# A change to a kernel

A Trainium2 kernel in raw Bass. Each change is traced through the code before it is run; then its result is given, and at the end why.

## The inputs

From the reference program:

~~~python
D_MODEL = 1024
BATCH = 1
SEQ = 1024
DEPTH = 1
HEAD_DIM = 64
ATT_GROUPS = ((128, 1), (512, 4), (2048, 16))
HEADS_PER_GROUP = 4
N_ATT_HEADS = HEADS_PER_GROUP * len(ATT_GROUPS)
ATT_WIDTH = N_ATT_HEADS * HEAD_DIM
ATT_MERGED = HEADS_PER_GROUP * HEAD_DIM
BLK = 128
POOL_WINDOWS = (2, 4, 8, 16)
POOL_GROUP_WIDTH = 3 * D_MODEL // 16
POOL_WIDTH = POOL_GROUP_WIDTH * len(POOL_WINDOWS)
D_FF = 4 * D_MODEL
N_IN = 3 * ATT_WIDTH + POOL_WIDTH + 2 * D_MODEL
NORM_EPS = 1e-6
ALIBI_MAX_BIAS = 8.0
GRID_W = 64
N_ATT_HEADS_2 = 8
ATT_HEAD_DIM = 64
D_ATT = N_ATT_HEADS_2 * ATT_HEAD_DIM
WIN_H_MAX = 8
WIN_W = 16
Q_BLOCK_W = 16
KV_BLOCK_W = Q_BLOCK_W + WIN_W
N_COL_BLOCKS = GRID_W // Q_BLOCK_W
D_REC = D_MODEL
N_REC_BLOCKS = 16
REC_BLOCK = D_REC // N_REC_BLOCKS
CONV_W = 4
LRU_C = 8.0
N_DIR = 2
D_FF_2 = 4 * D_MODEL
EPS = 1e-6
D_IN = 3 * D_ATT + 2 * D_REC + 2 * D_MODEL
SPLITS = [int(v) for v in np.cumsum([D_ATT, D_ATT, D_ATT, D_REC, D_REC, D_MODEL])]
def setup_inputs(seed=0):
    out = dict(first_inputs(seed))
    for name, value in second_inputs(seed + 1).items():
        if name != "x":
            out[name + "_2"] = value
    return out
def setup_inputs(seed=0):
    import zlib
    import numpy as np
    out = dict(_drawn_inputs(seed))
    spreads = {}
    factors = {'norm_mix_g': 4.162, 'norm_mlp_g': 3.072, 'rpb_2': 64.0, 'b_rg_a_2': 8.0, 'b_rg_i_2': 8.0}
    for name, (base, spread) in spreads.items():
        noise = np.random.default_rng([zlib.crc32(name.encode()), seed]).standard_normal(out[name].shape)
        drawn = base * np.exp(spread * noise) if base else spread * noise
        out[name] = __import__('jax').numpy.asarray(drawn.astype(out[name].dtype))
    for name, factor in factors.items():
        out[name] = (out[name] * factor).astype(out[name].dtype)
    return out
~~~

## The kernel

This version passes the check below. Parts that the changes do not touch are left out, as marked.

~~~python
from contextlib import ExitStack
import numpy as np
import concourse.bass as bass
from concourse import mybir
F32 = mybir.dt.float32
FR = mybir.dt.float32r
ALU = mybir.AluOpType
ACT = mybir.ActivationFunctionType
AXX = mybir.AxisListType.X
P = 128
S = 1024
D = 1024
KT = D // P
HC = 512
EPS = 1e-6
KB = 1024
# ... lines 17 to 28 left out
REC_ORDER = (0, 1, 6, 2, 3, 4, 5, 7)
# ... lines 30 to 58 left out
STAGES = {}
# ... lines 60 to 64 left out
    STAGES[_name] = Stage(_u, _t, _a, _d)
# ... lines 66 to 74 left out
def build(nc, xT, wstream, wff1, wff2, vecs, consts, mask2, bias2, outT, x2, hres, hff):
    ctx = ExitStack()
    with ctx:
# ... lines 78 to 87 left out
        a_hi = at("a_hi", [P, KT, S], A0, FR)
# ... lines 89 to 91 left out
        res = at("res", [P, KT, S], G0)
        zt = at("zt", [P, 2, S], Z0)
        w_raw = at("w_raw", [P, 2, S], W0)
        w_hi = at("w_hi", [P, 2, S], W0 + 8 * KB, FR)
        w_lo = at("w_lo", [P, 2, S], W0 + 16 * KB, FR)
# ... lines 97 to 113 left out
        mres = at("mres", [P, KT, S], B0)
# ... lines 115 to 137 left out
        rec = at("rec", [P, KT, S], B0)
        R0 = B0 + 32 * KB
        uh = at("uh", [P, S], R0, FR)
        ul = at("ul", [P, S], R0 + 4 * KB, FR)
        th = at("th", [P, 4, S], R0 + 8 * KB)
        uc = at("uc", [P, 2, S], R0 + 24 * KB)
        URW = S + 8
        y_in = at("y_in", [P, 2, S], Z0)
        tm = at("tm", [P, 2, S], T0 + 4 * URW)
        gt = at("gt", [P, S], T0 + 4 * URW + 8 * KB)
        r_hi = at("r_hi", [P, KT, S], R0, FR)
        r_lo = at("r_lo", [P, KT, S], B0, FR)
# ... lines 150 to 191 left out
        ones = const("ones", [P, 128])
        mhalf = const("mhalf", [P, 8])
        tick = const("tick", [P, 1])
        warm = const("warm", [P, 1])
# ... lines 196 to 214 left out
        pa = ctx.enter_context(nc.psum_tensor("pa", [P, 4, HC], F32))
# ... lines 216 to 226 left out
        def sem(name):
            if name not in sems:
                sems[name] = ctx.enter_context(nc.semaphore(name))
            return sems[name]
        s_w = [sem("s_w0"), sem("s_w1")]
        s_whi, s_wlo = sem("s_whi"), sem("s_wlo")
        s_mm, s_outA, s_outD = sem("s_mm"), sem("s_outA"), sem("s_outD")
# ... lines 234 to 256 left out
        PHI_STEPS = {10: 0, 18: 1, 26: 2, 34: 3, 43: 4, 47: 5}
        PLO_STEPS = {11: 0, 19: 1, 27: 2, 35: 3, 45: 4, 49: 5}
        block = ctx.enter_context(nc.Block())
        def load_unit(sp, u, slot, first=False):
# ... lines 261 to 276 stand in the diff
            wofs = kk * P if wofs is None else wofs
            mm = None
            for n, (w, x) in enumerate(((w_hi, xh), (w_hi, xl), (w_lo, xh))):
                for c in range(2):
                    mm = nc.tensor.matmul(out[0:m, c], w[0:kp, slot, wofs:wofs + m],
                                          x[0:kp, k, c * HC:(c + 1) * HC],
                                          start=first and n == 0, stop=last and n == 2)
            return mm
        def unit8(pe, u, slot, t, xh, xl, m=P, kp=P, nk=KT):
            pe.wait_ge(s_wlo, u + 1)
            mm = None
            for k in range(nk):
                mm = product(slot, pair(t), xh, xl, k, k == 0, k == nk - 1, m=m, kp=kp)
            mm.then_inc(s_mm, 1)
        @block.sync
        def _(sp):
            sp.dma_start(vec[:], vecs).then_inc(sem("s_vec"), 16)
            load_unit(sp, 0, 0, True)
            for k in range(KT):
                sp.dma_start(res[:, k], xT[k * P:(k + 1) * P]).then_inc(sem(f"s_big{k}"), 16)
# ... lines 297 to 302 left out
            def out_stage(b, src):
# ... lines 304 to 306 left out
                for n in range(KT + 2):
                    if n >= 2:
                        sp.wait_ge(s_outD, st.d + n - 1)
# ... lines 310 to 322 left out
                    else:
                        sp.wait_ge(s_wlo, st.u + n + 1)
                        sp.dma_start(w_raw[:, n % 2], wff1[q, :, 0, n % 2]).then_inc(sem("s_pw0"), 16)
# ... lines 326 to 443 left out
        NP_ = {1: N_PAIR1, 2: N_PAIR2}
# ... lines 445 to 462 left out
        def _(pool):
            nc.gpsimd.memset(ones[:], 1.0).then_inc(sem("s_pc"), 1)
# ... lines 465 to 468 left out
            def norm_lo():
                for k in range(1, KT, 2):
                    pool.wait_ge(sem("s_nh"), k + 1)
                    nc.gpsimd.tensor_tensor(a_lo[:, k], normed(k), a_hi[:, k].bitcast(F32),
                                            ALU.subtract).then_inc(sem("s_nlo"), 1)
# ... lines 474 to 483 left out
            def windows(t):
# ... lines 485 to 487 left out
                for lv in range(LEVELS[t]):
                    dst, src, shift = win[:, lv % 2], win[:, 1 - lv % 2], 1 << lv
                    pool.wait_ge(sem("s_win"), nwin[0])
                    if lv == 0:
                        nc.gpsimd.tensor_tensor(dst[:, PADL + 1:], z[:, 1:], z[:, 0:S - 1], ALU.add
                                                ).then_inc(sem("s_win"), 1)
                        ins = nc.gpsimd.tensor_tensor(dst[:, PADL:PADL + 1], z[:, 0:1], dst[:, PADL - 1:PADL], ALU.add)
# ... lines 495 to 500 left out
                    else:
                        ins = nc.gpsimd.tensor_tensor(dst[:, PADL:], src[:, PADL:], src[:, PADL - shift:SP_ - shift],
# ... lines 503 to 507 left out
            for m in range(N_ATT1):
# ... lines 509 to 519 left out
                pool.wait_ge(s_outA, STAGES["att1"].a + m + 1)
# ... lines 521 to 528 left out
            for j in range(N_PAIR2 * UNITS_PER_PAIR):
# ... lines 530 to 533 left out
                if idx in (0, 4, 12):
                    pool.wait_ge(sem(f"s_braw{o}"), 16 * (p + 1))
                if j >= 4:
                    pool.wait_ge(sem("s_add2"), j - 3)
# ... lines 538 to 556 stand in the diff
            def square(n, k, src=None):
                if k == 0:
                    if n:
                        act.wait_ge(sem("s_stat"), n)
                elif k >= 3:
                    act.wait_ge(sem("s_sqs"), 7 * n + k - 2)
                nc.scalar.activation(sqsum[:] if k == 0 else sq[:, k % 2], res[:, k] if src is None else src,
                                     ACT.Square).then_inc(sem("s_sq"), 1)
            def copy_rb(n):
                act.wait_ge(sem("s_bc"), SPREADS[n])
                nc.scalar.activation(rb[:], pa[:, 2:4].rearrange("p c n -> p (c n)"), ACT.Copy
                                     ).then_inc(sem("s_rb"), 1)
            def norm_hi():
                for k in range(KT):
                    act.wait_ge(sem("s_nd"), k + 1)
                    nc.scalar.activation(a_hi[:, k], normed(k), ACT.Copy).then_inc(sem("s_nh"), 1)
            def attention(b):
                st = STAGES[f"att{b}"]
# ... lines 575 to 578 left out
                npair = NP_[b]
# ... lines 580 to 583 left out
                def unit_out(m):
                    which, p = unit_of(b, m)
                    t = st.t + m
                    act.wait_ge(s_mm, t + 1)
                    if which == "z":
                        nc.scalar.activation(zf[:, p], pair_flat(t), ACT.Copy).then_inc(s_outA, 1)
                        return
                    if which == "ga":
                        if p == 0:
                            act.wait_ge(s_S, UNITS_PER_PAIR * (npair - 1))
                        nc.scalar.activation(ga_t[p][:], pair_flat(t), ACT.Copy).then_inc(s_outA, 1)
                        return
                    if which == "extra":
                        e = p
                        if e == EXTRA:
                            act.wait_ge(s_pv, nt)
                            nc.scalar.activation(zt[:, 0], pair_flat(t), ACT.Tanh, scale=0.5,
                                                 bias=hb[:, 4 + e:5 + e]).then_inc(s_outA, 1)
                            return
                        if e == 0:
                            act.wait_ge(s_vt, VB[b] * npair)
                        if e == 2:
                            act.wait_ge(s_S, UNITS_PER_PAIR * (npair - 1))
                        nc.scalar.activation((tg01 if e < 2 else tg23)[:, e % 2], pair_flat(t), ACT.Tanh, scale=0.5,
                                             bias=hb[:, 4 + e:5 + e]).then_inc(s_outA, 1)
# ... lines 609 to 616 left out
                    if b == 1:
# ... lines 618 to 621 left out
                        nc.scalar.activation(dst, src, ACT.Copy, scale=0.125 if which == 1 else 1.0).then_inc(s_outA, 1)
# ... lines 623 to 625 left out
                    if which == 0:
# ... lines 627 to 630 left out
                        last.then_inc(s_outA, 1)
# ... lines 632 to 725 left out
            def pool_hi(t):
                act.wait_ge(sem("s_pooled"), t + 1)
                nc.scalar.activation(phi[t][:], zf[:, t], ACT.Copy).then_inc(sem("s_phi"), 1)
            def a2_hi(p):
                act.wait_ge(sem("s_oev2"), 2 * (p + 1))
                nc.scalar.activation(att2_hi[:, p], o2[:, p % 2], ACT.Copy).then_inc(sem("s_ahi"), 1)
            act.wait_ge(sem("s_vec"), 16)
            nc.scalar.activation(hb[:, 0:4], V("b_in", 0, 4), ACT.Copy, scale=0.125).then_inc(sem("s_hb"), 1)
            nc.scalar.activation(hb[:, 4:20], V("b_in", 28, 16), ACT.Copy, scale=0.5).then_inc(sem("s_hb"), 1)
            nc.scalar.activation(hb[:, 44:76], V("b_rg", 0, 32), ACT.Copy, scale=0.5).then_inc(sem("s_hb"), 1)
# ... lines 736 to 738 left out
            nc.scalar.activation(cl[:, 1], cl[:, 0], ACT.Exp, scale=-1.0).then_inc(sem("s_hb"), 1)
            for k in range(KT):
                act.wait_ge(sem(f"s_big{k}"), 16)
                nc.scalar.activation(a_hi[:, k], res[:, k], ACT.Copy, scale=V("g_mix", k)).then_inc(sem("s_xh"), 1)
# ... lines 743 to 747 left out
            def row_out(n):
# ... lines 749 to 756 left out
                nc.scalar.activation(dst, src, ACT.Copy).then_inc(sem("s_rowc"), 1)
            def unit_split(u):
                split_hi(act, u, u % 2, u // 2, T_END[u - 2])
            def mixed_hi(i):
                act.wait_ge(s_mm, T_END[U_MIX1 if i >= 3 else U_MIX0])
                nc.scalar.activation(phi[i][:], mixed_out(i), ACT.Copy, scale=V("p_scale", i)).then_inc(sem("s_pmhi"), 1)
            def tanh(x, gate):
                act.wait_ge(sem("s_gate"), gate)
                nc.scalar.activation(x, x, ACT.Tanh, scale=0.5).then_inc(sem("s_tanh"), 1)
# ... lines 766 to 768 left out
            for g in range(3):
                nc.scalar.activation(mrow[g][:], mrow[g][:], ACT.Exp, scale=-1.0).then_inc(sem("s_rowe"), 1)
            for n in range(3):
                act.wait_ge(sem("s_scaled"), N_ATT1 - 2 + n)
                nc.scalar.activation(ga_t[n][:], ga_t[n][:], ACT.Tanh, scale=0.5).then_inc(sem("s_tanh"), 1)
            def att_hi(a):
                act.wait_ge(sem("s_mgd"), 2 * (a + 1))
                nc.scalar.activation(att1_hi[:, a], og[:, a], ACT.Copy).then_inc(sem("s_ahi"), 1)
# ... lines 777 to 795 left out
            unit_split(U_GP + 1)
            for n in range(KT):
                unit_split(U_GP + 2 * n + 2)
# ... lines 799 to 815 stand in the diff
                def opnd_hi(o, k, src):
                    nc.scalar.activation(opnd[o][0][:, k], src, ACT.Copy).then_inc(sem("s_xh"), 1)
                def bw_out(m):
                    act.wait_ge(s_outD, st.d + m + 1)
                    nc.scalar.activation(bw[:, m], zt[:, m % 2], ACT.Copy, scale=V(gain, m)).then_inc(sem("s_bw"), 1)
# ... lines 821 to 832 left out
                for m in range(KT):
                    if m < KT - 2:
                        split_hi(act, st.u + m + 2, m % 2, (st.u + m + 2) // 2, st.t + m + 1)
                    elif m == KT - 1:
                        act.wait_ge(s_mm, st.t + m + 1)
# ... lines 838 to 877 left out
            def ff_evict(b, i, n):
# ... lines 879 to 883 left out
                if n == 0:
# ... lines 885 to 887 left out
                    nc.scalar.activation(f_p1, bank(i % 2, 0), ACT.Copy).then_inc(sem("s_pcp"), 1)
                if n == 1:
# ... lines 890 to 892 left out
                    nc.scalar.activation(f_p5, bank(i % 2, 2), ACT.Copy).then_inc(sem("s_pcp"), 1)
# ... lines 894 to 921 left out
            def mlp(b):
# ... lines 923 to 970 left out
                for e in range(N2):
# ... lines 972 to 984 left out
                    if e == 35:
                        act.wait_ge(sem("s_kst"), N2 * q + e - 3)
                        nc.scalar.activation(k_p[:], pa[:], ACT.Copy).then_inc(sem("s_kcp"), 1)
# ... lines 988 to 992 left out
                def norm_squares(p):
# ... lines 994 to 998 left out
                    if b == 1:
# ... lines 1000 to 1003 left out
                        nc.scalar.activation(sqsum_g[:] if p == 0 else sq_g[:], res[:, m], ACT.Square,
                                             scale=V("g_fin", m)).then_inc(sem("s_sqg"), 1)
# ... lines 1006 to 1029 left out
            st = STAGES["gatt"]
            with act.Fori(0, KT - 5) as n:
                for o in range(2):
                    t1 = st.t + 2 * n + o + 1
                    split_hi(act, st.u + 2 * n + o + 2, (st.u + o) % 2, (st.u + o + 2) // 2 + n, t1)
                    if o == 0:
                        act.wait_ge(s_outA, st.a + n)
                        act.wait_ge(s_outD, st.d + n)
                        nc.scalar.activation(gate_b[:], hb[:, bass.ds(9 + n, 1)], ACT.Copy).then_inc(sem("s_gb"), 1)
                        act.wait_ge(sem("s_gb"), n + 1)
                        act.wait_ge(s_mm, t1)
                        nc.scalar.activation(zt[:, 0], pair_flat(st.t), ACT.Tanh, scale=0.5, bias=gate_b[:]
                                             ).then_inc(s_outA, 1)
            st = STAGES["rec"]
            s_thr = sem("s_thr")
            def u_out(c, u, t):
                act.wait_ge(s_mm, t + 1)
# ... lines 1047 to 1057 stand in the diff
                nc.scalar.activation(y_in[:, c % 2], pair_flat(t), ACT.Identity, bias=V("b_in", 20 + c)
                                     ).then_inc(s_outA, 1)
            def u_split(c):
                act.wait_ge(sem("s_conv"), c + 1)
                if c:
                    act.wait_ge(s_mm, gate_t(c - 1) + 4)
                nc.scalar.activation(uh[:], uc[:, c % 2], ACT.Copy).then_inc(sem("s_uh"), 1)
            def gate_t(c):
                return st.t + 3 + 6 * c
            def gate_out(c, u):
# ... lines 1068 to 1075 stand in the diff
                if c:
                    act.wait_ge(sem("s_rec"), c)
                nc.scalar.activation(gt[:], y_in[:, c % 2], ACT.Square).then_inc(sem("s_gsq"), 1)
                for d in range(2):
                    act.wait_ge(s_outA, st.a + (t - st.t) + 2 * d + 1)
# ... lines 1081 to 1096 stand in the diff
                y_out(c, st.u + 1 + 3 * c, st.t + 1 + 6 * c)
                u_split(c)
                if c < KT - 1:
                    u_out(c + 1, st.u + 2 + 3 * c, st.t + 2 + 6 * c)
                else:
                    split_hi(act, st.u + 25, (st.u + 23) % 2, (st.u + 25) // 2, st.t + 45)
                    act.wait_ge(sem("s_gelu"), KT - 1)
                    nc.scalar.activation(zt[:, 0], pair_flat(st.t + 44), ACT.Tanh, scale=0.5, bias=hb[:, 12:13]
                                         ).then_inc(s_outA, 1)
                gate_out(c, st.u + 3 + 3 * c)
# ... lines 1107 to 1113 stand in the diff
            split_hi(act, st.u + 2, st.u % 2, (st.u + 2) // 2, st.t + 1)
            act.wait_ge(sem("s_gelu"), KT)
            nc.scalar.activation(zt[:, 1], pair_flat(st.t), ACT.Tanh, scale=0.5, bias=hb[:, 13:14]).then_inc(s_outA, 1)
            for n in range(3, KT):
                rec_hi(n, REC_ORDER[n])
            with act.Fori(0, KT // 2 - 1) as i:
                for o in range(4):
                    split_hi(act, st.u + 4 * i + o + 3, (st.u + o + 1) % 2, (st.u + o + 3) // 2 + 2 * i,
                             st.t + 4 * i + o + 2)
                    if o >= 2:
                        n = 2 * i + o
                        act.wait_ge(s_outA, st.a + n - 1)
                        nc.scalar.activation(gate_b[:], hb[:, bass.ds(12 + n, 1)], ACT.Copy).then_inc(sem("s_gb"), 1)
                        act.wait_ge(sem("s_gb"), n + KT - 6)
# ... lines 1128 to 1135 stand in the diff
        def _(dve):
            def add_square(n, k):
                if k == 0:
                    return
# ... lines 1140 to 1147 left out
            def rms(n):
                dve.wait_ge(sem("s_stat"), n + 1)
                nc.vector.tensor_scalar(ms[:], pa[:, 0, 0:8], 1.0 / D, EPS, ALU.mult, ALU.add).then_inc(sem("s_ms"), 1)
# ... lines 1151 to 1156 left out
            def scale_tiles(n, gain, inplace=None):
                dve.wait_ge(sem("s_bc"), SPREADS[n] - (n == 2))
                bc = pa[:, 2:4].rearrange("p c n -> p (c n)")
                def lo(k):
                    dve.wait_ge(sem("s_nh"), k + 1)
                    nc.vector.tensor_tensor(a_lo[:, k], normed(k), a_hi[:, k].bitcast(F32),
                                            ALU.subtract).then_inc(sem("s_nle"), 1)
# ... lines 1164 to 1201 left out
            def attention(b):
# ... lines 1203 to 1206 left out
                npair = NP_[b]
# ... lines 1208 to 1242 left out
                ns = npair * STEPS_PER_PAIR
                for s in range(ns + 2):
# ... lines 1245 to 1252 left out
                    if b == 1 and s + 1 in PHI_STEPS:
                        pooled(PHI_STEPS[s + 1])
                    if b == 1 and s in PLO_STEPS:
                        pool_lo(PLO_STEPS[s])
# ... lines 1257 to 1264 stand in the diff
                dve.wait_ge(sem("s_ahi"), p + 3)
                nc.vector.tensor_tensor(att2_lo[:, p], o2[:, p % 2], att2_hi[:, p].bitcast(F32),
                                        ALU.subtract).then_inc(sem("s_alo"), 1)
            chain = sem("s_chain")
            nch = [0]
            def link(ins):
                nch[0] += 1
                ins.then_inc(chain, 1)
                dve.wait_ge(chain, nch[0])
            def softplus():
                dve.wait_ge(sem("s_vec"), 16)
                dve.wait_ge(sem("s_hb"), 5)
                link(nc.vector.tensor_tensor(gg[:], V("g_fin", 0, 8), V("g_ln1", 0, 8), ALU.mult))
                link(nc.vector.tensor_scalar(cl[:, 2], cl[:, 1], 2.0, None, ALU.add))
                link(nc.vector.reciprocal(cl[:, 3], cl[:, 2]))
                link(nc.vector.tensor_tensor(cl[:, 1], cl[:, 1], cl[:, 3], ALU.mult))
                link(nc.vector.tensor_tensor(cl[:, 2], cl[:, 1], cl[:, 1], ALU.mult))
# ... lines 1282 to 1307 left out
            def gate(x, t):
                dve.wait_ge(s_mm, t + 1)
# ... lines 1310 to 1323 left out
            def att_product(n, t):
                dve.wait_ge(sem("s_tanh"), n + 1)
                dve.wait_ge(s_mm, t + 1)
# ... lines 1327 to 1330 left out
            def merged_lo(b, k):
                dve.wait_ge(sem("s_mhi"), KT * (b - 1) + k + 1)
                nc.vector.scalar_tensor_tensor(out=a_lo[:, k], in0=(mres if b == 1 else res)[:, k], scalar=0.5,
                                               in1=a_hi[:, k].bitcast(F32), op0=ALU.mult, op1=ALU.subtract
                                               ).then_inc(sem("s_msplit"), 1)
# ... lines 1336 to 1338 left out
            for g in range(3):
                nc.vector.tensor_tensor(mrow[g][:], mrow[g][:], mmin[:], ALU.subtract).then_inc(sem("s_rowd"), 1)
# ... lines 1341 to 1343 left out
            for g in range(3):
                dve.wait_ge(sem("s_rowe"), g + 1)
                ins = nc.vector.tensor_tensor(lrow[:, g], lrow[:, g], mrow[g][:], ALU.mult)
# ... lines 1347 to 1369 left out
            for a in range(2):
                dve.wait_ge(sem("s_ahi"), a + 1)
                nc.vector.tensor_tensor(att1_lo[:, a], og[:, a], att1_hi[:, a].bitcast(F32),
                                        ALU.subtract).then_inc(sem("s_alo"), 1)
# ... lines 1374 to 1388 left out
            for n in range(KT):
# ... lines 1390 to 1394 left out
                else:
                    dve.wait_ge(sem("s_mrg"), n - 1)
# ... lines 1397 to 1399 left out
                else:
                    for k in range(KT - 1):
                        merged_lo(1, k)
                dve.wait_ge(s_mm, t + 2)
# ... lines 1404 to 1406 left out
                dve.wait_ge(sem("s_prod"), KT + n + 1)
                nc.vector.tensor_tensor(mres[:, n], mres[:, n], g, ALU.add).then_inc(sem("s_mrg"), 1)
            merged_lo(1, KT - 1)
# ... lines 1410 to 1418 stand in the diff
                    dve.wait_ge(sem("s_xh"), x_count(b, o, k))
                    nc.vector.tensor_tensor(opnd[o][1][:, k], src, opnd[o][0][:, k].bitcast(F32), ALU.subtract
                                            ).then_inc(sem("s_xl"), 1)
                def splits(m):
                    if m < 4:
                        opnd_lo(B11, m, bw[:, m, 0:HC])
                        dve.wait_ge(sem("s_xl"), x_count(b, B11, m))
                        nc.vector.tensor_tensor(bw[:, m, 0:HC], bw[:, m, HC:S], bw[:, m, 0:HC], ALU.subtract
# ... lines 1427 to 1433 left out
                    nc.vector.tensor_tensor(bw[:, k, 0:HC], bw[:, m, HC:S], bw[:, k, 0:HC], ALU.subtract
# ... lines 1435 to 1443 left out
                for m in range(KT):
                    if m < KT - 2:
                        split_lo(dve, st.u + m + 2, m % 2, st.t + m + 1)
                    dve.wait_ge(s_mm, st.t + m + 1)
                    dve.wait_ge(sem(f"s_xr{m % 2}"), 16 * (4 * (b - 1) + m // 2 + 1))
                    nc.vector.tensor_tensor(zt[:, m % 2], pair_flat(st.t + m), zt[:, m % 2], ALU.add
                                            ).then_inc(s_outD, 1)
# ... lines 1451 to 1473 left out
            def ff_lo(b, i, n):
# ... lines 1475 to 1477 left out
                if n == 6:
                    nc.vector.scalar_tensor_tensor(out=lo[:], in0=raw_of(i, n), scalar=-1.0, in1=hi[:].bitcast(F32),
                                                   op0=ALU.mult, op1=ALU.subtract).then_inc(sem("s_olo"), 1)
# ... lines 1481 to 1483 left out
            def ff_sum(b, i, second):
# ... lines 1485 to 1489 left out
                if second:
                    nc.vector.tensor_tensor(f_s34[:, 1], a12, f_s12[:, 1], ALU.subtract).then_inc(sem("s_fsum"), 1)
                    nc.vector.tensor_tensor(f_s34[:, 0], a11, a21, ALU.subtract).then_inc(sem("s_fsum"), 1)
# ... lines 1493 to 1702 left out
            for n in range(5):
                if n % 2 or n == 4:
                    split_lo(dve, st.u + n // 2 + 2, (st.u + n // 2) % 2, st.t + n + 1)
                dve.wait_ge(s_mm, st.t + n + 1)
                if n == 4:
                    dve.wait_ge(s_outA, st.a)
                tanh_ = zt[:, 0] if n == 4 else (tg01 if n < 2 else tg23)[:, n % 2]
                nc.vector.scalar_tensor_tensor(out=res[:, n], in0=tanh_, scalar=1.0,
                                               in1=pair_flat(st.t + n), op0=ALU.add, op1=ALU.mult
                                               ).then_inc(s_outD, 1)
            st = STAGES["gatt"]
            with dve.Fori(0, KT - 5) as n:
                for o in range(2):
                    split_lo(dve, st.u + 2 * n + o + 2, (st.u + o) % 2, st.t + 2 * n + o + 1)
                dve.wait_ge(s_outA, st.a + n + 1)
                nc.vector.scalar_tensor_tensor(out=res[:, bass.ds(5 + n, 1)].rearrange("p a b -> p (a b)"),
                                               in0=zt[:, 0], scalar=1.0,
                                               in1=pair_flat(st.t + 1), op0=ALU.add, op1=ALU.mult
                                               ).then_inc(s_outD, 1)
            st = STAGES["rec"]
            def conv(c):
                dve.wait_ge(s_outA, st.a + (1 if c == 0 else 3 + 6 * (c - 1)))
                if c >= 2:
                    dve.wait_ge(sem("s_rec"), c - 1)
                dst = uc[:, c % 2]
                w = [V("conv_w", 8 * j + c) for j in range(4)]
                link(nc.vector.tensor_scalar(dst, ur[c % 2][:, 0:S], w[0], V("conv_b", c), ALU.mult, ALU.add))
                for j in (1, 2, 3):
                    ins = nc.vector.scalar_tensor_tensor(out=dst, in0=ur[c % 2][:, j:j + S], scalar=w[j], in1=dst,
                                                         op0=ALU.mult, op1=ALU.add)
# ... lines 1733 to 1746 stand in the diff
                    ins = nc.vector.tensor_tensor_scan(tm[:, 0], a, i, 0.0, ALU.mult, ALU.add)
# ... lines 1748 to 1770 stand in the diff
                split_lo(dve, st.u + 5 + 3 * c, (st.u + 1 + 3 * c) % 2, st.t + 7 + 6 * c)
            for i in range(2):
                nc.vector.memset(ur[i][:], 0.0).then_inc(sem("s_urpad"), 1)
# ... lines 1774 to 1796 stand in the diff
                nc.vector.tensor_tensor(r_lo[:, k], rec[:, k], r_hi[:, k].bitcast(F32), ALU.subtract
                                        ).then_inc(sem("s_rlo"), 1)
            def gated(t1, n, z):
                dve.wait_ge(s_outA, st.a + n)
                dve.wait_ge(s_mm, t1)
                nc.vector.scalar_tensor_tensor(out=zt[:, z], in0=zt[:, z], scalar=1.0,
                                               in1=pa[:, 2 * z:2 * z + 2].rearrange("p c n -> p (c n)"),
                                               op0=ALU.add, op1=ALU.mult).then_inc(sem("s_gz"), 1)
# ... lines 1805 to 1814 stand in the diff
                    t1 = st.t + 4 * i + o + 2
# ... lines 1816 to 1824 stand in the diff
            scale_tiles(4, V("g_lnf", 0, 8), "s_nrm")
        @block.tensor
        def _(pe):
            def stats(n, at_bank=0):
# ... lines 1829 to 1832 left out
                for i in range(8):
                    mm = nc.tensor.matmul(pa[:, at_bank, i:i + 1], sqsum[:, i * P:(i + 1) * P], ones[:, 0:1],
                                          start=True, stop=True)
                mm.then_inc(sem("s_stat"), 1)
                if n == 2:
                    pe.wait_ge(sem("s_sqgs"), 7)
                    for i in range(8):
                        mm = nc.tensor.matmul(pa[:, 1, i:i + 1], sqsum_g[:, i * P:(i + 1) * P], ones[:, 0:1],
# ... lines 1841 to 1849 left out
            def enter(name):
                st = STAGES[name]
                if st.a:
                    pe.wait_ge(s_outA, st.a)
                if st.d:
                    pe.wait_ge(s_outD, st.d)
                return st
            def attention(b):
                st = STAGES[f"att{b}"]
                s_in, in0 = (sem("s_scaled"), 0) if b == 1 else (s_outA, st.a)
# ... lines 1860 to 1863 left out
                npair = NP_[b]
                batches = [0]
                def fill(m0, m1):
                    for i in range(m0, m1):
# ... lines 1868 to 1871 left out
                        if k == 0 and r == 0:
                            pe.wait_ge(s_wlo, u + 1)
                            if m >= 2:
                                pe.wait_ge(s_outA, st.a + m - 1)
# ... lines 1876 to 1884 left out
                        if r == 5 and k == KT - 1:
                            mm.then_inc(s_mm, 1)
# ... lines 1887 to 2005 left out
            def pool_product(u, out, blocks):
# ... lines 2007 to 2012 left out
                mm.then_inc(s_mm, 1)
            def mix(sb):
                u = U_MIX1 if sb else U_MIX0
                pe.wait_ge(s_wlo, u + 1)
                pe.wait_ge(sem("s_plo"), 3 * (sb + 1))
                for o in range(3):
# ... lines 2019 to 2025 left out
                    else:
                        pe.wait_ge(s_outA, N_ATT1)
                    out = pa[:, 2 * o - 2:2 * o] if o else pair(T_MIX1 if sb else T_MIX0)
                    pool_product(u, out, [(P * j, 3 * sb + k) for j, (k, oo) in enumerate(MIX_BLOCKS) if oo == o])
            def att_out(u, t, n):
# ... lines 2031 to 2033 left out
                mm.then_inc(s_mm, 1)
# ... lines 2035 to 2038 left out
            pe.wait_ge(s_outA, N_ATT1 - 1)
# ... lines 2040 to 2043 left out
            pe.wait_ge(s_wlo, U_GA5 + 1)
            pe.wait_ge(sem("s_pmlo"), 1)
            for k in range(KT):
                mm = product(U_GA5 % 2, pair(T_GA5), a_hi, a_lo, k, k == 0, k == KT - 1)
                if k == KT - 1:
                    mm.then_inc(s_mm, 1)
# ... lines 2050 to 2054 left out
            pe.wait_ge(s_wlo, U_AO0 + 1)
# ... lines 2056 to 2066 left out
            pe.wait_ge(s_wlo, U_AO1 + 1)
# ... lines 2068 to 2073 left out
            for n in range(KT):
                u, t = U_GP + 2 * n, T_GP + 2 * n
                pe.wait_ge(sem("s_gate"), 5 + n)
                pe.wait_ge(sem("s_prod"), 7 + n)
                unit8(pe, u, u % 2, t, a_hi, a_lo)
                pe.wait_ge(s_wlo, u + 2)
# ... lines 2080 to 2086 stand in the diff
                    elif b == 1:
                        pe.wait_ge(sem("s_gate" if m == 0 else "s_prod"), 13 + 3 * m)
                    pe.wait_ge(s_wlo, st.u + m + 1)
                    for k in range(KT):
                        if m == 0:
                            pe.wait_ge(sem("s_msplit"), KT * (b - 1) + k + 1)
                        mm = product(m % 2, pair(m), a_hi, a_lo, k, k == 0, k == KT - 1)
                    mm.then_inc(s_mm, 1)
            out_stage(1)
            def mlp(b):
                q = b - 1
                st = STAGES[f"out{b}"]
                banks = (0, 2, 0, 2, 3, 1, 3)
                def pair_product(i, n):
# ... lines 2101 to 2112 left out
                    elif i == 0:
                        pe.wait_ge(s_outD, st.d + (KT - 1 if n == 0 else KT))
# ... lines 2115 to 2165 left out
                                                  skip_group_check=True)
                    mm.then_inc(sem("s_kst6"), 1)
            mlp(1)
            stats(2)
# ... lines 2170 to 2182 stand in the diff
                    mm.then_inc(s_mm, 1)
            pe.wait_ge(s_outD, st.d + 3)
            unit8(pe, st.u + 2, st.u % 2, st.t + 4, att2_hi, att2_lo, nk=4)
            st = STAGES["gatt"]
            with pe.Fori(0, KT - 5) as n:
                pe.wait_ge(s_outD, st.d + n - 1)
                pe.wait_ge(s_outA, st.a + n)
# ... lines 2190 to 2198 stand in the diff
                pe.wait_ge(s_wlo, u + 1)
                pe.wait_ge(sem("s_ul"), c + 1)
                for o in range(4):
                    pe.wait_ge(s_outA, st.a + t + o - st.t - 1)
                    mm = product(u % 2, pair(t + o), uh3, ul3, 0, True, True, wofs=o * P)
                    mm.then_inc(s_mm, 1)
            uh3 = uh[:].unsqueeze(1)
            ul3 = ul[:].unsqueeze(1)
# ... lines 2207 to 2211 left out
            st = STAGES["mrg2"]
            pe.wait_ge(s_outA, st.a - 1)
            unit8(pe, st.u, st.u % 2, st.t, a_hi, a_lo)
            def projected(u, slot, n, o):
                pe.wait_ge(s_outD, st.d + n - 1)
                pe.wait_ge(s_wlo, u + 1)
# ... lines 2218 to 2228 stand in the diff
                projected(st.u + 13 + o, (st.u + 1 + o) % 2, 6 + o, o)
            out_stage(2)
            mlp(2)
            stats(4)
# ... lines 2233 to 2403 left out
~~~

## The check

Each version is built for the chip and then run in the instruction-level simulator with its race detector on. The run must end, and the outputs must be finite and agree with the reference within bounds. A version can fail by a data race, a semaphore race, a deadlock, NaN or inf, wrong values, a read of memory that it has not written, or a refusal by the build. The simulator fills memory that was never written with NaN and refuses most reads of bytes that still belong to an earlier tile.

## Change 1, to the kernel above

~~~diff
--- before.py
+++ after.py
@@ -261,16 +261,16 @@
             if not first:
                 sp.wait_ge(s_wlo, u - 1)
             sp.dma_start(w_raw[:, slot:slot + 1], wstream[:, bass.ds(u, 1)]).then_inc(s_w[slot], 16)
-        def split_hi(act, u, slot, half_u, t_free):
+        def split_hi(act, u, slot, half_u, t_free, n=S):
             act.wait_ge(s_w[slot], 16 * (half_u + 1))
             if t_free is not None:
                 act.wait_ge(s_mm, t_free)
-            nc.scalar.activation(w_hi[:, slot], w_raw[:, slot], ACT.Copy).then_inc(s_whi, 1)
-        def split_lo(dve, u, slot, t_free):
+            nc.scalar.activation(w_hi[:, slot, 0:n], w_raw[:, slot, 0:n], ACT.Copy).then_inc(s_whi, 1)
+        def split_lo(dve, u, slot, t_free, n=S):
             dve.wait_ge(s_whi, u + 1)
             if t_free is not None:
                 dve.wait_ge(s_mm, t_free)
-            nc.vector.tensor_tensor(w_lo[:, slot], w_raw[:, slot], w_hi[:, slot].bitcast(F32),
+            nc.vector.tensor_tensor(w_lo[:, slot, 0:n], w_raw[:, slot, 0:n], w_hi[:, slot, 0:n].bitcast(F32),
                                     ALU.subtract).then_inc(s_wlo, 1)
         def product(slot, out, xh, xl, k, first, last, kk=None, m=P, wofs=None, kp=P):
             kk = k if kk is None else kk
@@ -538,19 +538,6 @@
                 w0 = 0 if hf else 128
                 nc.gpsimd.tensor_tensor(bm[:, j % 4], braw[:, 2 * o + hh, w0:w0 + 384], msk[:, 2 * o + hf],
                                         ALU.add).then_inc(sem("s_bm"), 1)
-            def u_lo(c):
-                pool.wait_ge(sem("s_uh"), c + 1)
-                if c:
-                    pool.wait_ge(s_mm, STAGES["rec"].t + 6 * c + 1)
-                nc.gpsimd.tensor_tensor(ul[:], uc[:, c % 2], uh[:].bitcast(F32), ALU.subtract).then_inc(sem("s_ul"), 1)
-            u_lo(0)
-            for c in range(KT):
-                pool.wait_ge(sem("s_gpoly"), c + 1)
-                nc.gpsimd.tensor_tensor(gt[:], gt[:], y_in[:, c % 2], ALU.mult).then_inc(sem("s_gin"), 1)
-                if c < KT - 1:
-                    u_lo(c + 1)
-                pool.wait_ge(sem("s_scan"), 2 * c + 2)
-                nc.gpsimd.tensor_tensor(tm[:, 0], tm[:, 0], tm[:, 1], ALU.add).then_inc(sem("s_dirs"), 1)
             norm_power(3)
         @block.scalar
         def _(act):
@@ -799,17 +786,20 @@
                 tanh(gp_t[n % 2][:], 6 + n)
                 if n < KT - 1:
                     unit_split(U_GP + 2 * n + 3)
+            def merged_hi(b, k):
+                if b == 1:
+                    act.wait_ge(sem("s_mrg"), k + 1)
+                else:
+                    act.wait_ge(s_outD, STAGES["mrg2"].d + k + 1)
+                nc.scalar.activation(a_hi[:, k], (mres if b == 1 else res)[:, k], ACT.Copy, scale=0.5
+                                     ).then_inc(sem("s_mhi"), 1)
             def out_stage(b):
                 st = STAGES[f"out{b}"]
                 n = 1 if b == 1 else 3
-                act.wait_ge(s_mm, st.t - (1 if b == 1 else 0))
-                for k in range(KT):
-                    if b == 1:
-                        act.wait_ge(sem("s_mrg"), k + 1)
-                    else:
-                        act.wait_ge(s_outD, STAGES["mrg2"].d + k + 1)
-                    nc.scalar.activation(a_hi[:, k], (mres if b == 1 else res)[:, k], ACT.Copy, scale=0.5
-                                         ).then_inc(sem("s_mhi"), 1)
+                if b == 1:
+                    act.wait_ge(s_mm, st.t - 1)
+                    for k in range(KT):
+                        merged_hi(1, k)
                 gain = "g_mlp" if b == 1 else "g_ln2"
                 if b == 1:
                     unit_split(STAGES["out1"].u + 1)
@@ -1047,11 +1037,14 @@
                 act.wait_ge(sem("s_urpad"), 2)
                 if c >= 2:
                     act.wait_ge(sem("s_conv"), c - 1)
+                if c:
+                    split_hi(act, u + 2, u % 2, (u + 2) // 2, t + 1)
                 nc.scalar.activation(ur[c % 2][:, 2:2 + S], pair_flat(t), ACT.Identity, bias=V("b_in", 12 + c)
                                      ).then_inc(s_outA, 1)
-                split_hi(act, u + 2, u % 2, (u + 2) // 2, t + 1)
+                if c == 0:
+                    split_hi(act, u + 2, u % 2, (u + 2) // 2, t + 1)
             def y_out(c, u, t):
-                split_hi(act, u + 2, u % 2, (u + 2) // 2, t + 1)
+                split_hi(act, u + 2, u % 2, (u + 2) // 2, t + 1, HC)
                 act.wait_ge(s_mm, t + 1)
                 if c >= 2:
                     act.wait_ge(sem("s_rec"), c - 1)
@@ -1068,8 +1061,8 @@
                 t = gate_t(c)
                 for o in range(4):
                     act.wait_ge(s_mm, t + o + 1)
-                    if c and o == 0:
-                        act.wait_ge(sem("s_scan"), 2 * c)
+                    if c and o % 2 == 0:
+                        act.wait_ge(sem("s_scan"), 2 * c - 1 + o // 2)
                     nc.scalar.activation(th[:, o], pair_flat(t + o), ACT.Tanh, scale=0.5,
                                          bias=hb[:, 44 + 8 * o + c:45 + 8 * o + c]).then_inc(s_outA, 1)
                 split_hi(act, u + 2, u % 2, (u + 2) // 2, t + 4)
@@ -1081,16 +1074,14 @@
                     nc.scalar.activation(tm[:, d], th[:, 2 * d], ACT.Tanh, scale=cl[:, 4, 8 * d + c:8 * d + c + 1],
                                          bias=cl[:, 4, 8 * d + c:8 * d + c + 1]).then_inc(s_thr, 1)
                     act.wait_ge(s_thr, 3 * c + d + 1)
+                    nc.scalar.activation(tm[:, d], tm[:, d], ACT.Relu, scale=-1.0).then_inc(sem("s_neg"), 1)
                     nc.scalar.activation(th[:, 2 * d], th[:, 2 * d], ACT.Exp, scale=cl[:, 5, 8 * d + c:8 * d + c + 1],
                                          bias=cl[:, 5, 8 * d + c:8 * d + c + 1]).then_inc(sem("s_dec"), 1)
-                act.wait_ge(sem("s_gin"), c + 1)
-                nc.scalar.activation(gt[:], gt[:], ACT.Tanh, scale=0.7978845608028654).then_inc(s_thr, 1)
                 for d in range(2):
                     act.wait_ge(sem("s_neg"), 2 * c + d + 1)
                     nc.scalar.activation(tm[:, d], tm[:, d], ACT.Sqrt).then_inc(sem("s_root"), 1)
-                if c:
-                    act.wait_ge(sem("s_warm"), c)
-                nc.scalar.activation(warm[:], ones[:, 0:1], ACT.Tanh).then_inc(sem("s_warm"), 1)
+                act.wait_ge(sem("s_gin"), c + 1)
+                nc.scalar.activation(gt[:], gt[:], ACT.Tanh, scale=0.7978845608028654 * 0.044715).then_inc(s_thr, 1)
             act.wait_ge(sem("s_cldone"), 1)
             u_out(0, st.u, st.t)
             for c in range(KT):
@@ -1107,7 +1098,12 @@
             act.wait_ge(s_mm, gate_t(KT - 1) + 4)
             st = STAGES["mrg2"]
             def rec_hi(n, k):
-                act.wait_ge(sem("s_rec"), KT if n >= 3 else KT - 1)
+                if k == KT - 1:
+                    act.wait_ge(sem("s_rec"), KT)
+                elif n < 3:
+                    act.wait_ge(sem("s_rec"), KT - 1)
+                else:
+                    act.wait_ge(sem("s_scan"), 2 * KT - (k < 4))
                 nc.scalar.activation(r_hi[:, k], rec[:, k], ACT.Copy).then_inc(sem("s_rhi"), 1)
             for n in range(3):
                 rec_hi(n, REC_ORDER[n])
@@ -1128,8 +1124,13 @@
                         act.wait_ge(s_outD, st.d + n - 1)
                         nc.scalar.activation(zt[:, o - 2], pair_flat(st.t + o - 1), ACT.Tanh, scale=0.5,
                                              bias=gate_b[:]).then_inc(s_outA, 1)
-            for o in range(2):
-                split_hi(act, st.u + 15 + o, (st.u + 13 + o) % 2, (st.u + 15 + o) // 2, st.t + 14 + o)
+            act.wait_ge(s_mm, st.t + 11)
+            for k in range(6):
+                merged_hi(2, k)
+            split_hi(act, st.u + 15, (st.u + 13) % 2, (st.u + 15) // 2, st.t + 14)
+            merged_hi(2, 6)
+            split_hi(act, st.u + 16, (st.u + 14) % 2, (st.u + 16) // 2, st.t + 15)
+            merged_hi(2, 7)
             out_stage(2)
             mlp(2)
         @block.vector
@@ -1257,8 +1258,8 @@
                     if b == 2 and s >= 11 and (s - 11) % 8 == 0:
                         a2_lo((s - 11) // 8)
                 if b == 2:
+                    a2_lo(npair - 1)
                     weights(3 * npair + EXTRA)
-                    a2_lo(npair - 1)
                 else:
                     weights(N_ATT1 - 1)
             def a2_lo(p):
@@ -1410,9 +1411,6 @@
             unit_split(U_GP + 2 * KT + 1)
             def out_stage(b):
                 st = STAGES[f"out{b}"]
-                if b == 2:
-                    for k in range(KT):
-                        merged_lo(b, k)
                 q = b - 1
                 n = 1 if b == 1 else 3
                 def opnd_lo(o, k, src):
@@ -1733,14 +1731,18 @@
                     if j < 3:
                         link(ins)
                 ins.then_inc(sem("s_conv"), 1)
+            def input_part(c, d):
+                dve.wait_ge(s_outA, st.a + 3 + 6 * c + 2 * d + 2)
+                i = th[:, 2 * d + 1]
+                nc.vector.scalar_tensor_tensor(out=i, in0=i, scalar=1.0, in1=uc[:, c % 2], op0=ALU.add, op1=ALU.mult
+                                               ).then_inc(sem("s_iu"), 1)
             def direction(c, d):
                 a, i = th[:, 2 * d], th[:, 2 * d + 1]
                 dve.wait_ge(sem("s_dec"), 2 * c + d + 1)
-                link(nc.vector.scalar_tensor_tensor(out=i, in0=i, scalar=1.0, in1=uc[:, c % 2],
-                                                    op0=ALU.add, op1=ALU.mult))
                 dve.wait_ge(sem("s_root"), 2 * c + d + 1)
                 link(nc.vector.scalar_tensor_tensor(out=tm[:, d], in0=a, scalar=1.0, in1=tm[:, d],
                                                     op0=ALU.add, op1=ALU.mult))
+                dve.wait_ge(sem("s_iu"), 2 * c + d + 1)
                 link(nc.vector.scalar_tensor_tensor(out=i, in0=i, scalar=0.5, in1=tm[:, d],
                                                     op0=ALU.mult, op1=ALU.mult))
                 if d == 0:
@@ -1748,23 +1750,28 @@
                 else:
                     ins = nc.vector.tensor_tensor_scan(tm[:, 1, ::-1], a[:, ::-1], i[:, ::-1], 0.0, ALU.mult, ALU.add)
                 ins.then_inc(sem("s_scan"), 1)
-            def guards(c):
+            def gelu_arg(c):
                 dve.wait_ge(sem("s_gsq"), c + 1)
-                nc.vector.tensor_scalar(gt[:], gt[:], 0.044715, 1.0, ALU.mult, ALU.add).then_inc(sem("s_gpoly"), 1)
-                for d in range(2):
-                    dve.wait_ge(sem("s_thr"), 3 * c + d + 1)
-                    nc.vector.tensor_scalar(tm[:, d], tm[:, d], -1.0, 0.0, ALU.mult, ALU.max).then_inc(sem("s_neg"), 1)
+                nc.vector.scalar_tensor_tensor(out=gt[:], in0=gt[:], scalar=1.0 / 0.044715, in1=y_in[:, c % 2],
+                                               op0=ALU.add, op1=ALU.mult).then_inc(sem("s_gin"), 1)
+            def u_lo(c):
+                dve.wait_ge(sem("s_uh"), c + 1)
+                if c:
+                    dve.wait_ge(s_mm, st.t + 6 * c + 1)
+                nc.vector.tensor_tensor(ul[:], uc[:, c % 2], uh[:].bitcast(F32), ALU.subtract).then_inc(sem("s_ul"), 1)
             def gelu(c):
                 dve.wait_ge(sem("s_thr"), 3 * c + 3)
                 nc.vector.scalar_tensor_tensor(out=gt[:], in0=gt[:], scalar=1.0, in1=y_in[:, c % 2],
                                                op0=ALU.add, op1=ALU.mult).then_inc(sem("s_gelu"), 1)
             def output(c):
+                dve.wait_ge(sem("s_scan"), 2 * c + 2)
+                nc.vector.tensor_tensor(tm[:, 0], tm[:, 0], tm[:, 1], ALU.add).then_inc(sem("s_dirs"), 1)
                 dve.wait_ge(sem("s_dirs"), c + 1)
                 dve.wait_ge(sem("s_gelu"), c + 1)
                 nc.vector.scalar_tensor_tensor(out=rec[:, c], in0=gt[:], scalar=0.5, in1=tm[:, 0],
                                                op0=ALU.mult, op1=ALU.mult).then_inc(sem("s_rec"), 1)
             def unit_y(c):
-                split_lo(dve, st.u + 3 + 3 * c, (st.u + 1 + 3 * c) % 2, st.t + 2 + 6 * c)
+                split_lo(dve, st.u + 3 + 3 * c, (st.u + 1 + 3 * c) % 2, st.t + 2 + 6 * c, HC)
             def unit_u(c):
                 split_lo(dve, st.u + 1 + 3 * c, (st.u - 1 + 3 * c) % 2, st.t + 3 + 6 * (c - 1))
             def unit_gates(c):
@@ -1774,23 +1781,24 @@
             split_lo(dve, st.u + 2, st.u % 2, st.t + 1)
             conv(0)
             unit_y(0)
+            u_lo(0)
             unit_u(1)
-            conv(1)
-            unit_gates(0)
             for c in range(KT):
-                guards(c)
+                input_part(c, 0)
+                input_part(c, 1)
+                unit_gates(c)
+                gelu_arg(c)
+                if c < KT - 1:
+                    conv(c + 1)
                 direction(c, 0)
                 if c < KT - 1:
                     unit_y(c + 1)
+                    u_lo(c + 1)
+                gelu(c)
                 direction(c, 1)
-                gelu(c)
                 if c < KT - 1:
                     unit_u(c + 2)
                 output(c)
-                if c < KT - 2:
-                    conv(c + 2)
-                if c < KT - 1:
-                    unit_gates(c + 1)
             st = STAGES["mrg2"]
             def rec_lo(n, k):
                 dve.wait_ge(sem("s_rhi"), n + 1)
@@ -1805,10 +1813,8 @@
                 dve.wait_ge(sem("s_gz"), n + 1)
                 r = res[:, bass.ds(n, 1)].rearrange("p a b -> p (a b)")
                 nc.vector.tensor_tensor(r, r, zt[:, z], ALU.add).then_inc(s_outD, 1)
-            for n in range(3):
-                rec_lo(n, REC_ORDER[n])
             split_lo(dve, st.u + 2, st.u % 2, st.t + 1)
-            for n in range(3, KT):
+            for n in range(KT):
                 rec_lo(n, REC_ORDER[n])
             with dve.Fori(0, KT // 2 - 1) as i:
                 for o in range(4):
@@ -1816,9 +1822,14 @@
                     split_lo(dve, st.u + 4 * i + o + 3, (st.u + o + 1) % 2, t1)
                     if o >= 2:
                         gated(t1, 2 * i + o - 2, o - 2)
-            for o in range(2):
-                split_lo(dve, st.u + 15 + o, (st.u + 13 + o) % 2, st.t + 14 + o)
-                gated(st.t + 14 + o, 6 + o, o)
+            for k in range(6):
+                merged_lo(2, k)
+            split_lo(dve, st.u + 15, (st.u + 13) % 2, st.t + 14)
+            gated(st.t + 14, 6, 0)
+            merged_lo(2, 6)
+            gated(st.t + 15, 7, 1)
+            merged_lo(2, 7)
+            split_lo(dve, st.u + 16, (st.u + 14) % 2, st.t + 15)
             out_stage(2)
             mlp(2)
             rms(4)
@@ -2080,7 +2091,9 @@
                 pe.wait_ge(sem("s_prod"), 8 + n)
                 pool_product(u + 1, pair(t + 1), [(P * k, k) for k in range(NPOOL)])
             def out_stage(b):
-                st = enter("out2") if b == 2 else STAGES["out1"]
+                st = STAGES[f"out{b}"]
+                if b == 2:
+                    pe.wait_ge(s_outA, st.a)
                 for m in range(KT):
                     if m >= 2:
                         pe.wait_ge(s_outD, st.d + m - 1)
@@ -2170,13 +2183,15 @@
             broadcast(2)
             broadcast(3, diag_r, 0)
             attention(2)
-            st = enter("gat0")
+            st = STAGES["gat0"]
             pe.wait_ge(sem("s_alo"), N_PAIR2 + 2)
             for j in range(2):
                 pe.wait_ge(s_wlo, st.u + j + 1)
                 for o in range(2):
                     if j:
                         pe.wait_ge(s_outD, st.d + o + 1)
+                    else:
+                        pe.wait_ge(s_outA, st.a - 1 + o)
                     for k in range(4):
                         mm = product((st.u + j) % 2, pair(st.t + 2 * j + o), att2_hi, att2_lo, k, k == 0, k == 3,
                                      wofs=(2 * k + o) * P)
@@ -2190,9 +2205,13 @@
                 unit8(pe, st.u + 2 * n, st.u % 2, st.t, a_hi, a_lo)
                 pe.wait_ge(s_outD, st.d + n)
                 unit8(pe, st.u + 2 * n + 1, (st.u + 1) % 2, st.t + 1, att2_hi, att2_lo, nk=4)
-            st = enter("rec")
+            st = STAGES["rec"]
             def proj(c_out, u, t):
-                if t - st.t >= 2:
+                if t == st.t:
+                    pe.wait_ge(s_outA, st.a)
+                elif t == st.t + 1:
+                    pe.wait_ge(s_outD, st.d)
+                else:
                     pe.wait_ge(s_outA, st.a + t - st.t - 1)
                 unit8(pe, u, u % 2, t, a_hi, a_lo)
             def gates(c, u, t):
@@ -2218,11 +2237,19 @@
                 for k in range(KT):
                     mm = product(slot, pa[:, 2 * o:2 * o + 2], r_hi, r_lo, k, k == 0, k == KT - 1)
                 mm.then_inc(s_mm, 1)
-            with pe.Fori(0, KT // 2 - 1) as i:
+            def gate_pair(i):
                 for o in range(2):
                     pe.wait_ge(s_outA, st.a + 2 * i + o)
                     unit8(pe, st.u + 4 * i + o + 1, (st.u + o + 1) % 2, st.t + o + 1, a_hi, a_lo)
-                pe.wait_ge(sem("s_rlo"), KT)
+            gate_pair(0)
+            pe.wait_ge(s_wlo, st.u + 4)
+            for n, k in enumerate(REC_ORDER):
+                pe.wait_ge(sem("s_rlo"), n + 1)
+                mm = product((st.u + 1) % 2, pa[:, 0:2], r_hi, r_lo, k, n == 0, n == KT - 1)
+            mm.then_inc(s_mm, 1)
+            projected(st.u + 4, st.u % 2, 1, 1)
+            with pe.Fori(1, KT // 2 - 1) as i:
+                gate_pair(i)
                 for o in range(2):
                     projected(st.u + 4 * i + 3 + o, (st.u + 1 + o) % 2, 2 * i + o, o)
             for o in range(2):
~~~

### Trace

1. Hunks in order.
 - split_hi/split_lo gain a width n.
 - The GpSimd block (u_lo, GELU product, direction sum) goes; s_ul, s_gin, s_dirs move to VectorE.
 - merged_hi is factored out.
 - u_out splits before evicting for c > 0; y_out splits HC columns; gate_out waits s_scan in halves.
 - Relu replaces VectorE's negation (s_neg); the GELU tanh moves last with a new scale; s_warm goes.
 - rec_hi waits are refined; the mrg2 tail interleaves merged_hi/merged_lo.
 - a2_lo moves before weights; input_part, gelu_arg and a new VectorE loop order arrive.
 - PE: enter is split up for out2, gat0 and rec; the first projection follows REC_ORDER.

2. Does the narrow split cover every read? y_out(c) splits unit st.u+3+3c, and unit_y(c) splits lo of that same unit at HC. Its user is gates(c), called with st.u+3+3c, reading `wofs=o * P` for o = 0..3: columns 0..511. Every other unit is still split at 1024, so nothing stale is read.

3. Unit order on VectorE. Before the loop: 2, 3, 4. Trip c: 5+3c, 6+3c, 7+3c; trip 6 ends on 25, trip 7 gives 26. mrg2 starts at 25, so its first split is 27. ScalarE runs y_out (3+3c), u_out (4+3c, or 25 at c=7), gate_out (5+3c). The sequences agree, so the s_whi and s_wlo counts hold.

4. Can VectorE and ScalarE wait on each other? Trip c on VectorE first needs the gate evictions `st.a + 3 + 6 * c + 2 * d + 2`: evictions are u0=1, y0=2, u1=3, gates(0)=4..7, so d=0 needs 5 and d=1 needs 7, the th[:,1] and th[:,3] outputs. gates(c) need ul(c), made in trip c-1 (or before the loop). ScalarE then runs Square (s_rec ≥ c, set in trip c-1), tanh, Relu, Exp, Sqrt, and s_gin c+1, given by gelu_arg before conv(c+1). It reaches y_out(c+1) without direction(c). VectorE's unit_y(c+1) waits for that y_out's split, and u_lo(c+1) for u_split(c+1), which needs s_conv c+2, already given by conv(c+1). unit_u(c+2) needs u_out(c+2), which precedes gate_out(c+1). gate_out(c+1) waits s_scan 2c+1 and 2c+2; direction(c,1) depends on nothing after u_split(c+1). Trip 7 skips the c+1 pieces. No cycle in the printed lines.

5. Is an early u_out split blocked? It needs the load of u+2, gated by s_wlo ≥ u+1, hence lo of unit u, already used by PE. No.

6. th halves. For c=1, o=0 waits s_scan 1, so scan (0,0) has finished with th[:,0] and th[:,1]; o=2 waits 2. Scans increment in VectorE order. input_part's in-place write to th[:,2d+1] is followed by `dve.wait_ge(sem("s_iu"), 2 * c + d + 1)` before its read, which matters because the Trainium skill says the VectorE drain does not make a same-engine read-after-write safe.

7. tm and gt. Relu reads tm after s_thr 3c+d+1, Sqrt after s_neg, VectorE after s_root. Overwriting tm and gt at c waits s_rec c through Square. s_thr's third increment is still the GELU tanh, so gelu's 3c+3 holds. Arithmetic: 0.79788·0.044715·(y²+1/0.044715)·y equals the old argument; Relu(-x) equals max(-x,0).

8. uc and ur reuse. conv(c+1) waits s_rec c, which orders input_part(c-1) and the splits of c-1 before the overwrite. u_out(c+1) waits s_conv c, so conv(c-1) has read ur. y_out(c+1) waits s_rec c before replacing y_in of c-1. At c=7, zt[:,0] shares bytes with y_in[:,0]; s_gelu 7 means gelu(6), its last reader, is done.

9. r_hi overlays uh, ul, th and uc at 4 KB a slot: k=0 uh, 1 ul, 2–3 th[:,0:2], 4–5 th[:,2:4], 6 uc[0], 7 uc[1]. k=0,1 follow the last gate matmul (`gate_t(KT - 1) + 4`); k=6 has s_rec 7; k=2,3 have s_scan 15, k=4,5 s_scan 16, k=7 s_rec 8. Each meets its last reader, and rec[:,2..5] were complete by s_rec 7. rec_lo overwrites rec[:,k] only after s_rhi n+1.

10. The PE's first projection waits s_wlo st.u+4, then s_rlo n+1 per k in REC_ORDER; unit st.u+3 and slot match the old loop's o=0. Its dropped wait, s_outD st.d-1, was met earlier in PE order. The loop then covers i = 1, 2; start on n == 0 and stop on n == 7 give one accumulation group.

11. The mrg2 tail. a_hi's last mrg2 reader is gate tile st.t+10, so `act.wait_ge(s_mm, st.t + 11)` is exact. merged_hi k waits outD k+1, merged_lo follows s_mhi 9+k. split_hi(15) waits tile 13, VectorE splits 15 and gates 6; merged_hi 6 then merged_lo 6; ScalarE's split(16) needs only tile 14; gated 7 releases merged_hi 7; split_lo(16) closes. This cannot lock. out2 continues at its units 2 onward.

12. out2 drops its s_outD wait: could pair(0) hold data gated still reads? gated reads pa, and mix uses `pa[:, 2 * o - 2:2 * o] if o else pair(...)` for three simultaneous outputs, so pairs are apart from pa. The gate pairs are released by s_outA st.a. The zt DMA waits in the sync stage are left out.

13. rec: gatt's six tiles keep parity, so pair(rec.t) was read by ScalarE (s_outA) and pair(rec.t+1) by VectorE (s_outD). y_in over zt is covered because tile st.t+1 waited s_outD. gat0: pair(st.t) needs all but the last eviction, `st.a - 1 + o`; s_alo N_PAIR2+2 follows VectorE's earlier attention work. a2_lo ahead of weights only needs ScalarE's a2_hi not to wait on that lo split; ScalarE's order there is left out, but the split it precedes is the last one.

14. Removed GpSimd waits: norm_power(3) now reaches its own waits sooner; those are left out. Whether s_warm has a later waiter is likewise unseen.

15. No fault in the printed lines. The riskiest new access is r_hi laid over th before the last recurrence output, closed by `act.wait_ge(sem("s_scan"), 2 * KT - (k < 4))`. The forecast is a pass, with residual doubt on the left-out sync and attention lines.

Verdict before the run: it passes the check (chance of passing: 84 in 100).

### Result

The version passed the check. It also gave the right result on a Trainium2 chip.

## Why change 1 passed

A near version deadlocked:

~~~text
DeadlockException: Deadlock detected!
simulate(): machine quiescent with 44 timeline(s) still parked — deadlock:
  core 0 I-10398: parked on SemWait { wait: SyncWait { sync_type: semaphore, id: 123, ant_name: Some("s_pw0"), wait_mode: sem_ge_imm, wait_value: Some(288), wait_reg: None }, receive_overhead_ns: 7 }
  core 0 I-1507: parked on SemWait { wait: SyncWait { sync_type: semaphore, id: 146, ant_name: Some("s_ms"), wait_mode: sem_ge_imm, wait_value: Some(4), wait_reg: None }, receive_overhead_ns: 35 }
[cut]
~~~

From that version to this one:

~~~diff
--- before.py
+++ after.py
@@ -1787,6 +1787,5 @@
                 input_part(c, 0)
                 input_part(c, 1)
-                if c < KT - 1:
-                    unit_gates(c)
+                unit_gates(c)
                 gelu_arg(c)
                 if c < KT - 1:
~~~

The place most easily broken is the regrouped `s_wlo` ledger on VectorE, where the count serves as the unit number. The line that keeps it right is `unit_gates(c)`, run in every trip including c = 7. It splits unit `st.u + 5 + 3 * c`, so the last trip supplies rec unit 26, which is `mrg2` unit `st.u + 1`. ScalarE's `gate_out` splits the high half of that same unit unconditionally.

The near version guarded that line with `if c < KT - 1`, so every later `s_wlo` count stood one short. By the printed code, most later waits are met by the next split. In `out2`, splits stop at m = 5 (`if m < KT - 2`), so the matmul wait `st.u + m + 1` at m = 7, which needs `st.u + 8`, can never be met. The sync queue's `sp.wait_ge(s_wlo, st.u + n + 1)` likely stops at the same count, withholding a `s_pw0` load. That fits the waiter at `s_pw0` 288. The waiter at `s_ms` 4 fits GpSimd's `norm_power(3)`, whose count comes from `rms(4)`, left behind the stalled out stage; the message prints no `s_wlo` waiter among its two lines, so this pairing is likely.

The rule comes from the code: each unit needs exactly one low split, in unit order.

The trace in hindsight. The forecast was right. Step 3 decided it: VectorE's units run 2, 3, 4, then 5+3c, 6+3c, 7+3c, trip 6 ending on 25 and "trip 7 gives 26", with the first `mrg2` split at 27. That 26 is exactly the one the near version lost.



Steps 12, 13 and 14 rested on left-out lines: the `pair` banks and `zt` DMA waits, ScalarE's order around `a2_hi`, and `norm_power(3)`. Step 2's unit number for the PE's gate products also came from `gate_out`, because the PE's call is not printed. The passing run settles these for the simulator, and the right result on a chip was reported separately.

To carry over. When a software-pipelined loop is regrouped and a semaphore's count doubles as a unit number, list the units each engine produces through the last trip and into the next stage; one lost split may not stall until a later stage, here `out2`, two stages after the `rec` loop.
